# A change to a kernel

A Trainium2 kernel in raw Bass. Each change is traced through the code before it is run; then its result is given, and at the end why.

## The inputs

From the reference program:

~~~python
D_MODEL = 1024
BATCH = 1
SEQ = 1024
DEPTH = 1
DEC_BATCH = 8
DEC_SEQ = 1
PAST_LEN = 2048
PAGE_SIZE = 128
H_A = 4
HD_A = 64
G_B = 4
CHUNK_B = 128
W_B = 256
H_C = 4
HD_C = 64
DILATED_PAIRS = ((128, 1), (512, 4), (2048, 16))
WINDOW_C = 2048
N_BUCKETS = 32
MAX_DIST = 2048
POOL_WINDOWS = (2, 4, 8, 16)
G_D = 4
C_D = 64
POOL_BUF = 15
N_BRANCH = 4
MIX_W = 256
Q_BLOCK = 128
D_IN = 3 * H_A * HD_A + H_A + 2 * W_B + 3 * H_C * HD_C + G_D * C_D
N_EXPERTS = 16
N_GROUPS = 4
TOP_K = 2
D_EXPERT = 256
ALPHA = (2 * DEPTH) ** 0.25
BETA = (8 * DEPTH) ** -0.25
LN_EPS = 1e-5
NEG_INF = -1e30
kernel_name = 'hybrid_fox_gmlp_dilated_pool_moe_step'
~~~

The reference program's inputs, by name, type and shape:

~~~text
x_prompt: float32 [1, 1024, 1024]
x_sample: float32 [8, 1, 1024]
cache_k_a: float32 [1, 160, 128, 4, 64]
cache_v_a: float32 [1, 160, 128, 4, 64]
cache_logf_a: float32 [1, 160, 128, 4]
state_k_c: float32 [1, 8, 2048, 4, 64]
state_v_c: float32 [1, 8, 2048, 4, 64]
state_pool_d: float32 [1, 8, 15, 256]
page_table: int32 [8, 16]
w_in: float32 [1, 1024, 2308]
b_forget: float32 [1, 4]
sgu_ln_g: float32 [1, 256]
sgu_ln_b: float32 [1, 256]
w_spatial: float32 [1, 4, 128, 128]
b_spatial: float32 [1, 4, 128]
t5_table: float32 [32, 4]
w_pool: float32 [1, 4, 64, 64]
pool_scale: float32 [1, 256]
w_gate: float32 [1, 1024, 4096]
b_gate: float32 [1, 4, 1024]
w_branch: float32 [1, 4, 256, 1024]
w_out: float32 [1, 1024, 1024]
ln1_g: float32 [1, 1024]
ln1_b: float32 [1, 1024]
w_router: float32 [1024, 16]
b_router: float32 [16]
w1: float32 [1, 16, 1024, 256]
w3: float32 [1, 16, 1024, 256]
w2: float32 [1, 16, 256, 1024]
ln2_g: float32 [1, 1024]
ln2_b: float32 [1, 1024]
~~~

## The kernel

This version passes the check below. Parts that the changes do not touch are left out, as marked.

~~~python
import math
from contextlib import ExitStack
import numpy as np
import concourse.bass as bass
from concourse import mybir
F32 = mybir.dt.float32
F32R = mybir.dt.float32r
I32 = mybir.dt.int32
U32 = mybir.dt.uint32
ALU = mybir.AluOpType
ACT = mybir.ActivationFunctionType
AX = mybir.AxisListType
P = 128
D = 1024
KD = D // P
SEQ = 1024
NT = SEQ // P
# ... lines 18 to 22 left out
H = 4
HD = 64
W = 256
NE = 16
# ... lines 27 to 35 left out
OVER = (2 * TOK - 2) // P
SLOTS = (NE + OVER) * P
TBW = SEQ + P
WM = D + W
# ... lines 40 to 42 left out
RORDER = (8, 0, 1, 2, 3, 4, 5, 6, 7)
# ... lines 44 to 50 left out
def rows(t):
    return P if t < NT else NB
def build(nc, a):
    ctx = ExitStack()
    with ctx:
        names = [0]
        BASE = 16512
        def at(off, shape, dt=F32):
            names[0] += 1
            return ctx.enter_context(placed(nc, f"b{names[0]}_{off}", shape, dt, BASE + off))
        sems = {}
        GOES_ON = {
            "hid": ("sc", 64), "h": ("sc_free", 64), "hs": ("ex", 64), "htr": ("pv", 16), "hT": ("evicted", 45),
            "xtr": ("proj", 45), "xh": ("pt0", 64), "xl": ("ks", 24), "w13h": ("kq", 24), "w13l": ("dv", 24),
# ... lines 65 to 70 stand in the diff
            name = GOES_ON.get(name, (name, 0))[0]
            if name not in sems:
                sems[name] = ctx.enter_context(nc.semaphore(name))
            return sems[name]
        def N(name, count):
            return GOES_ON[name][1] + count
        TOKB = KD * TOK * 4
        XT, OT, MT, RING = 0, TOKB, 2 * TOKB, 3 * TOKB
        RINGB = TOKB + 8192
        QK = RING + RINGB
        VR = QK + 16384
        PD = VR + 8192
        BI = PD + 8192
        TMP = BI + 16384
# ... lines 85 to 93 left out
        fb = at(BI, [P, H, SEQ])
# ... lines 95 to 99 left out
        s_nat = at(TMP, [P, SW])
        o = TMP + SW * 4
        ident = at(o, [P, P]); o += 512
        nat = at(o, [P, 2, 512]); NAT = o; o += 4096
        PSB = o; o += 8192
# ... lines 105 to 153 left out
        halves = [at(PSB, [P, SEQ]), at(PSB + 4096, [P, SEQ])]
        pbuf = [halves + [at(OT + 2 * (TOKB // 4) + o, [P, SEQ]) for o in (0, 4096)],
                halves + [at(NAT, [P, SEQ]), at(TMP, [P, SEQ])]]
# ... lines 157 to 160 left out
        tb_row = at(PSB, [P, TBW])
        oh_dec = at(OT + 23040, [NBUCK + 1, 4, P])
        t5 = at(OT + 25088, [NBUCK + 1, H])
        bands = at(PSB, [P, 4, 3, P])
        wpb = at(PSB + 6144, [P, 2, P])
        dT = at(RING, [P, 2, TOK])
        sd = at(PSB + 7168, [P, W])
        spool = at(RING + 16384, [P, 16, W])
        ps = ctx.enter_context(nc.psum_tensor("ps", [P, 8, 512], F32))
# ... lines 170 to 173 left out
        wS = [[at(RING + TOKB, [P, 4, 512], F32R), at(PSB, [P, 4, 512], F32R)],
# ... lines 175 to 188 left out
        WIDE = [sum(qt >= 4 for qt, _ in UNITS[:u]) for u in range(2 * len(PAIRS) + 1)]
# ... lines 190 to 199 left out
        STEPS_A = {4: "top", 5: "spread", 7: "total"}
        xH, xL = at(RING, [P, KD, TOK], F32R), at(XT, [P, KD, TOK], F32R)
        oH, oL = at(QK, [P, 4, 2, TOK], F32R), at(OT, [P, 4, 2, TOK], F32R)
        wg, wL = at(BI + 4608, [P, 2, WM + 1]), at(BI + 4608, [P, 2, WM + 1], F32R)
        wH = [at(PSB, [P, WM], F32R), at(RING + TOKB, [P, WM], F32R)]
        assert BI + 4608 + 8 * (WM + 1) <= TMP and 8 * WM // 2 + 512 <= 8192
        sg = at(BI + 256, [P, 2, CH])
        prod = at(BI + 256 + 8 * CH, [P, CH])
        WORDER = RORDER
        BATCHES = ((0, 4), (4, 6), (6, 9))
        DX = D + 4
        wo_raw = [at(OT, [P, KD, 512]), at(XT, [P, KD, 512])]
        wo_lo = [at(OT, [P, KD, 512], F32R), at(XT, [P, KD, 512], F32R)]
        wo_hi = [at(QK, [P, KD, 512], F32R), at(XT + 16384, [P, KD, 512], F32R)]
# ... lines 214 to 220 stand in the diff
        cmp = at(OT + 28672, [P, 20, 4, 4])
        cmp16 = at(OT + 28672, [P, OVER, NE])
        FREE = QK + 28672
        w13_raw = [at(o, [P, 4, 512]) for o in (FREE, FREE + 8192, XT, QK + 8192)]
        w13_hi = [at(XT + 8192 * (1 + j), [P, 4, 512], F32R) for j in range(3)]
        w13_lo = [at(o, [P, 4, 512], F32R) for o in (OT, OT + 8192, QK)]
        w2 = [at(o, [P, 2, D]) for o in (OT + 16384, OT + 24576)]
        w2_lo = at(MT, [P, 2, D], F32R)
        w2_hi = [at(o, [P, 2, D], F32R) for o in (MT + 16384 + 8 * DX, PSB)]
        xg = at(MT + 8192, [P, 2, DX])
        yo = at(MT + 8192 + 8 * DX, [P, 2, D])
        assert 8192 + 8 * DX + 16384 <= TOKB
        xT_hi = [at(QK + 16384, [P, KD, P], F32R), at(QK + 20480, [P, KD, P], F32R)]
        xT_lo = [at(TMP, [P, KD, P], F32R), at(NAT, [P, KD, P], F32R)]
# ... lines 235 to 237 left out
        assert FREE + 20480 <= TMP
        ln2 = at(FREE, [P, 2, D])
        junk = at(OT, [P, D])
        zeros = at(PSB + 4 * WM + 512, [P, DX // 2])
        CLEARED = 16 * 2 * (SLOTS // (2 * P))
        assert SLOTS // (2 * P) == 4 * (KD // 2) and 4 * WM + 512 + 2 * DX <= 8192
        rt = {}
        o = TMP + 4096
        for nm, shape, dt in (("before", [P, P], F32), ("ones2", [P, P], F32), ("valid", [P, 9], F32), ("tileno", [P, OVER], F32),
                              ("brow", [P, 16], F32), ("first", [P, 16], F32), ("base", [P, 16], F32), ("token", [P, 9], F32)):
            rt[nm] = at(o, shape, dt)
            o += 4 * int(np.prod(shape[1:]))
            o += -o % 32
        assert o <= TMP + SW * 4
        o = PSB
        for nm in ("s", "sel", "chosen", "gate", "oh0", "oh1", "rank", "over"):
            rt[nm] = at(o, [P, 9, 16])
            o += 576
        assert o <= PSB + 4 * WM
        o = PSB + 4 * WM + 512
        for nm in ("near", "far", "tmp", "tmp2"):
            rt[nm] = at(o, [P, 9, 16])
            o += 576
        assert o <= PSB + 8192
        o = RING + (NT + 1) * DX * 4
        o += -o % 32
        for nm, shape, dt in (("gsc", [P, 9, 4], F32), ("gin", [P, 9, 4], F32), ("gsum", [P, 9], F32), ("grec", [P, 9], F32), ("g0", [P, 9], F32), ("top", [P, 9], F32),
# ... lines 265 to 267 left out
            rt[nm] = at(o, shape, dt)
            o += 4 * int(np.prod(shape[1:]))
# ... lines 270 to 279 left out
        for j in range(NE - 8):
            QUEUE += [NE + over_order[j], j + 8]
        QUEUE += [NE + j for j in over_order[NE - 8:]]
        NQ = len(QUEUE)
        assert sorted(QUEUE) == list(range(NE + OVER))
        def emit_sp2(sp):
            def merge_weights(first, last):
                with sp.Fori(first // 2, last // 2) as i:
                    for u in range(2):
                        w0 = sp.snap(i * 2 + (1 + u), min_val=1, max_val=4 * KD)
                        src = a["w_merge"][bass.ds(i * 2 + u, 1)].rearrange("a p n -> (a p) n")
                        sp.wait_ge(S("merge_free"), w0)
                        sp.dma_start(wg[:, u, :], src).then_inc(S(f"wg{u}"), 16)
            merge_weights(0, 26)
            sp.wait_ge(S("mb"), 72)
            for k in range(2):
                sp.dma_start(wo_raw[0][:, 4 * k:4 * k + 4, :], a["w_out"][:, 4 * k:4 * k + 4, 0:512]).then_inc(S("wo0"), 16)
            sp.dma_start(wr[:], a["w_router"]).then_inc(S("wo"), 16)
# ... lines 298 to 300 left out
            for nm in ("before", "valid", "tileno", "first", "base", "token"):
                sp.dma_start(rt[nm][:], a[nm]).then_inc(S("rc"), 16)
            sp.dma_start(rt["brow"][:], a["b_router"].to_broadcast([P, NE])).then_inc(S("rc"), 16)
            def load_x(s):
                t = WORDER[s]
                r = rows(t)
# ... lines 307 to 310 left out
            for k in range(2):
                sp.dma_start(wo_raw[1][:, 4 * k:4 * k + 4, :], a["w_out"][:, 4 * k:4 * k + 4, 512:D]).then_inc(S(f"wo1_{k}"), 16)
            xs = a["xs"].rearrange("(t p) c -> t p c", p=P)
            used = {}
            def slots_of(q):
                if QUEUE[q] < NE:
                    return xs[QUEUE[q]]
                t = sp.snap(used[q] * QUEUE[q], min_val=0, max_val=NE + OVER - 1)
                return xs[bass.ds(t, 1)].rearrange("o p c -> (o p) c")
            def expert(q):
                if QUEUE[q] < NE:
                    return a["w13"][QUEUE[q]], a["w2"][QUEUE[q]]
                j = QUEUE[q] - NE
                e = sp.value_load(rt["tei"][0:1, j:j + 1], min_val=0, max_val=NE - 1)
# ... lines 325 to 332 left out
            def load_rows(q):
                if q >= 2:
                    sp.wait_ge(S("xl"), N("xl", 2 * (q - 1)))
                if QUEUE[q] >= NE:
                    j = QUEUE[q] - NE
                    used[q] = sp.value_load(rt["tei"][0:1, OVER + j:OVER + j + 1], min_val=0, max_val=1)
                    sp.wait_ge(S("scat_far"), 16 * 2 * (NT + 1))
                sp.dma_start(xg[:, q % 2, :], slots_of(q), cond=used.get(q)).then_inc(S(f"xg{q % 2}"), 16)
            def store_x1(s):
                t = WORDER[s]
                r = rows(t)
# ... lines 344 to 360 left out
            sp.wait_ge(S("mask"), len(BATCHES))
            sp.wait_ge(S("lg"), NT + 1)
# ... lines 363 to 391 left out
            for s in range(NT + 1):
                t = WORDER[s]
                r = rows(t)
                sp.dma_start(acc[0:r, s, 0:D], a["yd"][t * P:t * P + r, :]).then_inc(S(f"yg{s}"), 16)
            for s in range(NT + 1):
                t = WORDER[s]
                sp.wait_ge(S("y_ready"), s + 1)
                dst = a["y_p"][t * P:(t + 1) * P, :] if t < NT else a["y_s"]
                sp.dma_start(dst, acc[0:rows(t), s, 0:D]).then_inc(S("out"), 16)
# ... lines 401 to 406 left out
        def emit_pe2(pe, mm, tr):
            def mm3(out, hi, lo, mhi, mlo, start, stop):
                mm(out, hi, mhi, start=start, stop=False)
                mm(out, hi, mlo, start=False, stop=False)
                return mm(out, lo, mhi, start=False, stop=stop)
# ... lines 412 to 434 left out
            def y_half(s, n):
                t = WORDER[s]
                r = rows(t)
# ... lines 438 to 449 left out
                    m = mm3(ps[0:r, (s % 2) * 2 + n, :], mring[:, s % 3, k, 0:r], mL[:, k, t * P:t * P + r],
                            wo_hi[n][:, k, :], wo_lo[n][:, k, :], k == 0, k == KD - 1)
                if n == 1:
                    m.then_inc(S("y1"), 1)
            def batch_of(s):
                return sum(s >= b1 for _, b1 in BATCHES)
            def x1_transposes(s):
                r = rows(WORDER[s])
                pe.wait_ge(S("x1"), s + 1)
                if s == 0:
                    pe.wait_ge(S("wo"), 48)
                else:
                    pe.wait_ge(S("x1T"), s)
# ... lines 463 to 484 stand in the diff
            y_half(1, 1)
            for s in range(2, NT + 1):
                y_half(s, 0)
# ... lines 488 to 504 stand in the diff
                u = q % 2
                pe.wait_ge(S(f"xg{u}"), 16 * (q // 2 + 1))
                for half in range(2):
                    if q >= 1:
                        pe.wait_ge(S("xl"), N("xl", 2 * (q - 1) + half + 1))
                    for k in range(4):
                        m = tr(ps[:, 4 + half, k * P:(k + 1) * P], xg[:, u, (4 * half + k) * P:(4 * half + k + 1) * P])
                    m.then_inc(S("xtr"), 1)
            def hidden(q):
                u = q % 2
                if q >= 2:
                    pe.wait_ge(S("h"), N("h", q - 1))
                for half in range(2):
# ... lines 518 to 556 left out
        def emit_act2(act):
# ... lines 558 to 560 left out
            for n in range(4):
                with act.Fori(0, KD // 2) as i:
                    for c in range(2):
                        act.dma_start(xs0[bass.ds(i + 4 * n, 1), c].rearrange("g p n d -> (g p) n d"), z0).then_inc(S("xs0"), 16)
                    for j in range(6):
                        bias = wg[:, j // 3, WM:WM + 1]
# ... lines 567 to 570 left out
            def merged_high(s):
                t = WORDER[s]
                r = rows(t)
                if s >= 3:
                    act.wait_ge(S("y1"), s - 2)
                act.copy(mring[:, s % 3, :, 0:r], mT[:, :, t * P:t * P + r]).then_inc(S("mhi"), 1)
            act.wait_ge(S("merged"), 1)
            merged_high(1)
            for k in range(KD):
                act.wait_ge(S(f"wo1_{k // 4}"), 16)
                act.copy(wo_hi[1][:, k, :], wo_raw[1][:, k, :]).then_inc(S("wo1h"), 1)
            merged_high(2)
            def evict_x1T(s):
# ... lines 584 to 592 stand in the diff
                act.wait_ge(S("zeroed"), 2)
                for s in range(s0, s1):
                    r = rows(WORDER[s])
                    if r < P:
                        act.activation(rt["s"][0:r, s, :], ps[0:r, 6 + b % 2, s * NE:(s + 1) * NE], ACT.Sigmoid)
                        s0 = s + 1
                act.activation(rt["s"][:, s0:s1, :].rearrange("p t e -> p (t e)"), ps[:, 6 + b % 2, s0 * NE:s1 * NE], ACT.Sigmoid
                               ).then_inc(S("score"), 1)
            for s in range(NT + 1):
# ... lines 602 to 607 stand in the diff
                if s + 3 <= NT:
                    merged_high(s + 3)
                if s == 5:
                    scores(0)
                if s == 7:
                    scores(1)
            def w13_high(m):
                if m >= 3:
                    act.wait_ge(S("hid"), N("hid", m - 2))
                act.wait_ge(S(f"w13_{m % 4}"), 16 * (m // 4 + 1))
                act.copy(w13_hi[m % 3][:].rearrange("p k n -> p (k n)"), w13_raw[m % 4][:].rearrange("p k n -> p (k n)")
                         ).then_inc(S("w13h"), 1)
            def rows_high(q):
# ... lines 621 to 623 left out
                for half in range(2):
                    act.wait_ge(S("xtr"), N("xtr", 2 * q + half + 1))
                    act.copy(xT_hi[u][:, 4 * half:4 * half + 4, :].rearrange("p k r -> p (k r)"), ps[:, 4 + half, :]
# ... lines 627 to 632 left out
            def h_evict(q):
# ... lines 634 to 636 left out
                act.copy(hT_hi[:, q % 2].rearrange("p f r -> p (f r)"), ps[:, 6 + q % 2, 0:2 * P]).then_inc(S("hT"), 1)
            def out_low(q):
                u = q % 2
                act.wait_ge(S("dna"), N("dna", q + 1))
                act.wait_ge(S("xl"), N("xl", 2 * (q + 1)))
                if q >= 2:
                    act.wait_ge(S(f"ys{u}"), 16 * (q // 2))
                act.activation(yo[:, u, 0:512], ps[:, 2, :], ACT.Copy, scale=gt[:, q % 4, 1:2]).then_inc(S("ya"), 1)
                act.wait_ge(S("down"), N("down", q + 1))
                act.activation(yo[:, u, 512:D], ps[:, 3, :], ACT.Copy, scale=gt[:, q % 4, 1:2]).then_inc(S("yb"), 1)
            def w2_high(q):
                act.wait_ge(S(f"w2_{q % 2}"), 16 * (q // 2 + 1))
                if q == 1:
                    act.wait_ge(S("far"), 1)
                elif q >= 2:
# ... lines 652 to 660 stand in the diff
            rows_high(1)
            w13_high(3)
            w2_high(0)
            silu(0)
            h_evict(0)
            for q in range(NQ):
                if q + 2 < NQ:
                    w13_high(2 * q + 4)
                if q + 1 < NQ:
                    silu(q + 1)
                if q + 2 < NQ:
                    rows_high(q + 2)
                    w13_high(2 * q + 5)
# ... lines 674 to 677 left out
            for s in range(NT + 1):
                r = rows(WORDER[s])
# ... lines 680 to 691 left out
        def emit_dve2(dve, link, last_norm):
            dve.sem_inc(S("mp"), 2)
            def split_weights(g, wait, high_done):
                dve.wait_ge(S(f"wg{g}"), wait)
                dve.tensor_copy(wH[g][:], wg[:, g, 0:WM]).then_inc(S("wsplit"), 1)
                dve.wait_ge(S("wsplit"), high_done)
                dve.tensor_tensor(wL[:, g, 0:WM], wg[:, g, 0:WM], wH[g][:].bitcast(F32), ALU.subtract
# ... lines 699 to 739 left out
            def first_tile(chunks):
                t = WORDER[0]
                r = rows(t)
# ... lines 743 to 746 left out
            split_out_weights(KD - 2, KD - 1)
            split_out_weights(KD - 1, KD)
            first_tile(slice(0, KD - 1))
            merge_weight(KD // 2 - 1, 3, 1, True)
            dve.sem_inc(S("merged"), 1)
            first_tile(slice(KD - 1, KD))
            def merged_low(s):
                t = WORDER[s]
                r = rows(t)
                dve.wait_ge(S("mhi"), s)
                m = mT[:, :, t * P:t * P + r]
                dve.tensor_tensor(mL[:, :, t * P:t * P + r], m, mring[:, s % 3, :, 0:r].bitcast(F32), ALU.subtract).then_inc(S("mlo"), 1)
            merged_low(1)
# ... lines 760 to 765 stand in the diff
            link(dve.memset(rt["s"][:], 0.0))
            dve.sem_inc(S("zeroed"), 1)
            for k in range(KD):
                dve.wait_ge(S("wo1h"), k + 1)
                dve.tensor_tensor(wo_lo[1][:, k, :], wo_raw[1][:, k, :], wo_hi[1][:, k, :].bitcast(F32), ALU.subtract
                                  ).then_inc(S("wo1s"), 1)
            merged_low(2)
            R = rt
            def normed(s):
                r = rows(WORDER[s])
                dve.wait_ge(S(f"xin{s % 2}"), 16 * (s // 2 + 1))
                dve.wait_ge(S("y1"), s + 1)
                z = acc[0:r, s, 0:D]
# ... lines 779 to 804 left out
            def per_expert(v, n):
                return v.rearrange("p (o e) -> p o e", o=1).to_broadcast([P, n, NE])
            def per_token(v, n):
                return v.rearrange("p (t o) -> p t o", o=1).to_broadcast([P, n, NE])
            def choose(b):
                s0, s1 = BATCHES[b]
# ... lines 811 to 813 left out
                dve.wait_ge(S("score"), b + 1)
# ... lines 815 to 818 left out
                link(dve.tensor_reduce(cho4, cmp[:, 0:4 * n], AX.X, ALU.add))
                link(dve.tensor_scalar(cho4, cho4, 1.5, None, ALU.is_lt))
                link(dve.tensor_tensor(R["tmp"][:, sl], R["sel"][:, sl], R["chosen"][:, sl], ALU.mult))
                link(dve.tensor_reduce(R["gsc"][:, sl].rearrange("p t g -> p (t g)"),
                                       R["tmp"][:, sl].rearrange("p t (g e) -> p (t g) e", g=4), AX.X, ALU.add))
                ranks(R["gsc"][:, sl])
                link(dve.tensor_reduce(R["gin"][:, sl], cmp[:, 0:n], AX.X, ALU.add))
# ... lines 826 to 832 left out
                link(dve.tensor_reduce(R["top"][:, sl], R["tmp"][:, sl], AX.X, ALU.max))
                link(dve.tensor_tensor(R["oh0"][:, sl], R["tmp"][:, sl], per_token(R["top"][:, sl], n), ALU.is_equal))
                link(dve.tensor_tensor(R["oh1"][:, sl], R["chosen"][:, sl], R["oh0"][:, sl], ALU.subtract))
                link(dve.tensor_tensor(R["gate"][:, sl], R["s"][:, sl], R["chosen"][:, sl], ALU.mult))
                link(dve.tensor_reduce(R["gsum"][:, sl], R["gate"][:, sl], AX.X, ALU.add))
                link(dve.tensor_tensor(R["gate"][:, sl], R["gate"][:, sl], R["oh0"][:, sl], ALU.mult))
                link(dve.tensor_reduce(R["g0"][:, sl], R["gate"][:, sl], AX.X, ALU.add))
                link(dve.tensor_scalar(R["grec"][:, sl], R["gsum"][:, sl], 1e-30, ALPHA, ALU.max, ALU.mult))
                link(dve.reciprocal(R["grec"][:, sl], R["grec"][:, sl]))
                link(dve.tensor_tensor(R["gsum"][:, sl], R["gsum"][:, sl], R["g0"][:, sl], ALU.subtract))
                link(dve.tensor_tensor(R["g0"][:, sl], R["g0"][:, sl], R["gsum"][:, sl], ALU.subtract))
                dve.tensor_tensor(acc[:, sl, D], R["g0"][:, sl], R["grec"][:, sl], ALU.mult)
                dve.tensor_tensor(acc[:, sl, D + 1], R["gsum"][:, sl], R["grec"][:, sl], ALU.mult)
                link(dve.tensor_copy(acc[:, sl, D + 2], R["top"][:, sl]))
            def place(b):
# ... lines 848 to 855 stand in the diff
                dve.tensor_scalar(R["over"][:, sl], R["rank"][:, sl], P - 0.5, None, ALU.is_gt)
                link(dve.tensor_tensor(R["near"][:, sl], R["rank"][:, sl], per_expert(R["base"][:], n), ALU.add))
                link(dve.scalar_tensor_tensor(R["tmp"][:, sl], R["over"][:, sl], 1e6, R["near"][:, sl], ALU.mult, ALU.add))
                pick(R["tmp"], R["slotS"], sl)
                dve.sem_inc(S("near"), 1)
            def pick(v, to, sl):
                dve.tensor_tensor(R["far"][:, sl], R["oh0"][:, sl], v[:, sl], ALU.mult)
                link(dve.tensor_tensor(R["tmp2"][:, sl], R["oh1"][:, sl], v[:, sl], ALU.mult))
                dve.tensor_reduce(R["slotf"][:, 0, sl], R["far"][:, sl], AX.X, ALU.add)
                link(dve.tensor_reduce(R["slotf"][:, 1, sl], R["tmp2"][:, sl], AX.X, ALU.add))
                link(dve.tensor_copy(to[:, sl, :].rearrange("p t c -> p c t"), R["slotf"][:, :, sl]))
            def overflow():
                ne = R["pre"][:, NT + 1, :]
# ... lines 869 to 879 left out
                link(dve.tensor_reduce(R["te"][:], cmp16[:], AX.X, ALU.add))
                link(dve.tensor_scalar(R["tei"][:, 0:OVER], R["te"][:], float(NE - 1), None, ALU.min))
                link(dve.tensor_scalar(R["tei"][:, OVER:2 * OVER], R["te"][:], NE - 0.5, None, ALU.is_lt))
                dve.tensor_scalar(R["unused"][:], R["te"][:], NE - 0.5, 1e6, ALU.is_gt, ALU.mult)
                link(dve.tensor_scalar(R["first_e"][:], R["te"][:], -1.0, float(NE), ALU.mult, ALU.add))
                dve.sem_inc(S("routed"), 1)
            def far_slots():
                inc = R["inc"][:, 0, :]
                link(dve.tensor_tensor(R["so"][:], inc, R["nt"][:], ALU.subtract))
                link(dve.tensor_scalar(R["so"][:], R["so"][:], float(P), float(NE * P - P), ALU.mult, ALU.add))
# ... lines 890 to 911 left out
            def rows_low(q):
# ... lines 913 to 916 left out
                first = float(NE - e) if e < NE else rt["first_e"][:, e - NE:e - NE + 1]
                dve.tensor_scalar(rt["to"][:, q % 8:q % 8 + 1], xg[:, u, D + 3:D + 4], 0.0 if e < NE else rt["unused"][:, e - NE:e - NE + 1],
# ... lines 919 to 968 left out
            def finish(s):
                r = rows(WORDER[s])
# ... lines 971 to 979 left out
        def emit_pool2(pool):
            def scatter(slots, s, c, bound, sem):
                r = rows(WORDER[s])
                pool.indirect_dma_start(a["xs"], bass.IndirectOffsetOnAxis(rt[slots][0:r, s, c:c + 1], 0), acc[0:r, s, :], None,
                                        bounds_check=bound, oob_is_err=False).then_inc(S(sem), 16)
            pool.wait_ge(S("xs0"), CLEARED)
            for b, (s0, s1) in enumerate(BATCHES):
                pool.wait_ge(S("near"), b + 1)
                pool.wait_ge(S("x1"), s1)
                for s in range(s0, s1):
                    for c in range(2):
                        scatter("slotS", s, c, NE * P - 1, "scat")
            def add_rows(q):
# ... lines 993 to 997 left out
                pool.indirect_dma_start(a["yd"], bass.IndirectOffsetOnAxis(rt["to"][:, q % 8:q % 8 + 1], 0), yo[:, u, :], None,
# ... lines 999 to 1008 left out
        def _(sp):
            sp.dma_start(ident[:], a["ident"]).then_inc(S("ident"), 16)
# ... lines 1011 to 1102 left out
        def _(pe):
            mm = nc.tensor.matmul
            def tr(out, in_, n=P):
                return nc.tensor.transpose(out, in_, ident[0:n, 0:n])
            def project(chunk, t):
# ... lines 1108 to 1115 left out
                r = rows(t)
                for k in range(KD):
                    if t == NT:
                        for g in range(4):
                            c = slice(g * cw // 4, (g + 1) * cw // 4)
                            m = mm(ps[32 * g:32 * g + NB, j % 2, 0:cw // 4], xT[:, k, SEQ:TOK], w_ring[:, n % 2, k, c],
                                   start=(k == 0), stop=(k == KD - 1))
                    elif chunk in SPLIT:
# ... lines 1124 to 1128 left out
                        mm(ps[:, j % 2, :], hi, whi, start=(k == 0), stop=False)
                        mm(ps[:, j % 2, :], hi, wlo, start=False, stop=False)
                        m = mm(ps[:, j % 2, :], lo, whi, start=False, stop=(k == KD - 1))
                        if chunk == "qkc" and t == NT - 1 and k < KD - 1:
                            m.then_inc(S("pk"), 1)
                    else:
                        m = mm(ps[:, j % 2, 0:cw], xT[:, k, t * P:(t + 1) * P], w_ring[:, n % 2, k, 0:cw],
# ... lines 1136 to 1141 left out
            for n, (lo, hi) in enumerate(TB_PARTS):
                for h in range(H):
                    m = mm(ps[32 * h:32 * h + 32, 5 + n, 0:hi - lo], t5[:, h:h + 1].to_broadcast([NBUCK + 1, 32]), oh_rev[:, lo:hi],
                           start=True, stop=True)
            m.then_inc(S("tb_mm"), 1)
            for i in range(4):
                m = mm(ps[:, 4, i * H:(i + 1) * H], oh_dec[:, i, :], t5[:], start=True, stop=True)
            m.then_inc(S("tb_mm"), 1)
            def spatial(g):
# ... lines 1151 to 1156 left out
                mm(ps[:, 6 + g % 2, :].rearrange("p (t c) -> p t c", t=NT), wsp[:, g, :],
                   uv[:, 0:NT, W + 64 * g:W + 64 * g + 64], start=True, stop=True).then_inc(S("band_mm"), 1)
            def ob_transposes(*tiles):
                for t in tiles:
# ... lines 1161 to 1165 left out
                    r = rows(t)
# ... lines 1167 to 1212 left out
            for h in range(H):
                for half in range(2):
                    if n >= 2:
                        pe.wait_ge(S("fb"), n - 1)
                    for q in range(4):
                        m = mm(ps[:, 6 + n % 2, q * P:(q + 1) * P], lf[:, half * 4 + q, h:h + 1].to_broadcast([P, P]), tri_neg[:],
# ... lines 1219 to 1221 left out
                    if n == 2:
                        mm(ps[:, 3, 0:32], ones_neg[:], lpre[:].rearrange("p t h -> p (t h)"), start=True, stop=True).then_inc(S("fb_mm"), 1)
            def attention(br, bias_ready, v_of, side, tail):
                pt_used = [32 * br, 16 * br]
                def scores(u):
# ... lines 1227 to 1230 left out
                    for c in range(0, L, 512):
                        e = min(L, c + 512)
                        for hh in range(2):
                            lo = 64 * hh
                            bank = 2 * hh + (c // 512 if qt >= 4 else u % 2)
                            m = mm(ps[:, bank, 0:e - c], qT[lo:lo + 64, hp, qt * P:(qt + 1) * P], kT[lo:lo + 64, hp, c:e],
# ... lines 1237 to 1239 left out
                    if br == 0:
                        for hh in range(2):
                            bank = 2 * hh + ((L - 1) // 512 if qt >= 4 else u % 2)
                            w = (L - P) % 512
                            mm(ps[:, bank, w:w + P], ident[:], causal[:], start=False, stop=True).then_inc(S("sc"), 1)
# ... lines 1245 to 1259 left out
                def values(i):
# ... lines 1261 to 1263 left out
                    for a_ in range(2):
                        for hh in range(2):
                            col = 4 * (i % 2) + 2 * a_ + hh
                            mm(ps[64 * hh:64 * hh + 64, 6, W + a_ * P:W + (a_ + 1) * P], arec[:, col:col + 1].to_broadcast([P, 64]), ident[:],
# ... lines 1268 to 1272 left out
                    for k in range(2 * j + 2):
                        lo = 0 if k <= 2 * j else P
                        for hh in range(2):
                            m = mm(ps[64 * hh:64 * hh + 64, 6, lo:2 * P], v_of(k, 2 * hp + hh), pT_of(br, hh)[:, k, lo:2 * P],
# ... lines 1277 to 1289 left out
            def bias_a():
                pe.wait_ge(S("fb"), 8)
# ... lines 1292 to 1294 left out
                mm(ps[:, 5, 0:32], trisA[:], ltot[:], start=True, stop=True).then_inc(S("lsuf"), 1)
# ... lines 1296 to 1298 left out
            def side_a(i):
# ... lines 1300 to 1304 left out
                elif step == "spread":
                    pe.wait_ge(S("pt_free1"), 2 * WIDE[2 * i + 2])
                    pe.wait_ge(S("dmc"), 1)
                    mm(ps[:, 5, 0:32], mcol[0:32, 0:1].to_broadcast([32, P]), ident[0:32, 0:32],
                       start=True, stop=True).then_inc(S("dmb"), 1)
                elif step == "total":
                    pe.wait_ge(S("pt_free1"), 2 * WIDE[2 * i + 2])
                    pe.wait_ge(S("dsum"), 1)
                    mm(ps[:, 5, 0:32], ones[:], dsum[:], start=True, stop=True).then_inc(S("dtot"), 1)
# ... lines 1314 to 1317 left out
            def spread(br):
                pe.wait_ge(S("dmc"), br + 1)
                mm(ps[:, 6, P:P + 32], mcol[0:32, 0:1].to_broadcast([32, P]), ident[0:32, 0:32],
                   start=True, stop=True).then_inc(S("dmb"), 1)
            def total(br):
                pe.wait_ge(S("dsum"), br + 1)
                mm(ps[:, 6, 2 * P:2 * P + 32], ones[:], dsum[:], start=True, stop=True).then_inc(S("dtot"), 1)
            def values_a(s):
# ... lines 1326 to 1331 left out
                for r in range(nr):
                    a_, g = half * 8 + r, r % 4
                    w = (b * 17 + a_) * H
                    m = mm(ps[32 * g:32 * g + 32, 2 + b % 2, 0:W], pA[:, w:w + 32], kv[:, half, r, :],
                           start=(a_ < 4), stop=(a_ >= 13))
                m.then_inc(S("dv"), 1)
            def values_of_c(b, half):
# ... lines 1339 to 1342 left out
                for r in range(4):
                    w = (b * 4 + r) * H
                    m = mm(ps[32 * r:32 * r + 32, 5, half * W:(half + 1) * W], pC[:, w:w + 32], values_c(b)[:, r, :], start=True, stop=True)
                m.then_inc(S("dv"), 1)
            def heads_out(br, bank):
                pe.wait_ge(S("vo"), N("vo", NB * (br + 1)))
                for b in range(NB):
                    for f in range(2):
                        m = mm(ps[:, bank, 384 + 2 * (NB * f + b):386 + 2 * (NB * f + b)], vo[:, b, f * P:(f + 1) * P], sel[:, 2 * f:2 * f + 2],
                               start=True, stop=True)
                m.then_inc(S("heads"), 1)
            steps = {"top_c": lambda: top(1), "spread_c": lambda: spread(1), "total_c": lambda: total(1)}
# ... lines 1355 to 1373 left out
            for g in range(4):
# ... lines 1375 to 1378 left out
                mm(pg[:, 1:NT, :], bands[:, g, 1, :], vp[:, 1:NT, col], start=True, stop=False)
                mm(pg[:, 1:NT, :], bands[:, g, 2, :], vp[:, 0:NT - 1, col], start=False, stop=True)
                mm(pg[:, 0, :], bands[:, g, 0, :], vp[:, 0, col], start=True, stop=True).then_inc(S("band_mm"), 1)
            heads_out(0, 6)
            pe.wait_ge(S("dn"), 5)
            for t in range(NT + 1):
# ... lines 1385 to 1388 left out
                r = rows(t)
# ... lines 1390 to 1394 left out
            for f in range(2):
                for c in range(3):
                    n = f * 3 + c
                    if n >= 2:
                        pe.wait_ge(S("oDn"), n - 1)
                    mm(ps[:, n % 2, 0:CH], wpb[:, f, :], dT[:, f, c * CH:(c + 1) * CH],
                       start=True, stop=True).then_inc(S("po_mm"), 1)
            def bias_c():
                pe.wait_ge(S("tb_in"), 64)
                pe.wait_ge(S("oDn"), 6)
# ... lines 1405 to 1414 left out
            emit_pe2(pe, mm, tr)
        @block.scalar
        def _(act):
            def evict(chunk, t):
                j = pj_index(chunk, t)
                act.wait_ge(S("proj"), j + 1)
                r = rows(t)
                src = ps[0:r, j % 2, :]
                if t == NT:
                    q = CHUNKS[chunk][1] // 4
                    if chunk == "vfa":
                        act.wait_ge(S("cleared"), 2)
                        act.copy(fa[0:NB, NT, :], ps[96:96 + NB, j % 2, q - H:q])
                    for g in range(4):
# ... lines 1429 to 1431 left out
                        else:
                            m = act.copy(s_nat[0:NB, SC[chunk] + g * q:SC[chunk] + (g + 1) * q], src)
# ... lines 1434 to 1439 left out
                if chunk in ("qka", "qkc"):
# ... lines 1441 to 1445 left out
                    act.copy(nat[:, t % 2, :], src).then_inc(S("evicted"), 1)
                elif chunk == "vfa":
# ... lines 1448 to 1450 left out
                    act.copy(va[:, t, :], src[:, 0:W])
                    act.copy(fa[:, t, :], src[:, W:W + H]).then_inc(S("evicted"), 1)
                else:
# ... lines 1454 to 1456 left out
                    act.copy(vp[:, t, :], src).then_inc(S("evicted"), 1)
            def x_high(chunk, t):
# ... lines 1459 to 1463 left out
                act.copy(xS[chunk != "uv"][t % 2][:], xT[:, :, t * P:(t + 1) * P]).then_inc(S("ph"), 1)
            def w_high(chunk):
# ... lines 1466 to 1468 left out
                for k in range(KD):
# ... lines 1470 to 1474 left out
                    act.copy(w_part(chunk, k), w_ring[:, n % 2, k, :]).then_inc(S("ph"), 1)
# ... lines 1476 to 1485 left out
            for n, (lo, hi) in enumerate(TB_PARTS):
                m = act.copy(tb_row[:, lo:hi], ps[:, 5 + n, 0:hi - lo])
            m.then_inc(S("tb_src"), 1)
            act.wait_ge(S("tb_mm"), 2)
            act.copy(bC[:].rearrange("p s h -> p (s h)"), ps[:, 4, 0:16]).then_inc(S("tb_src"), 1)
# ... lines 1491 to 1503 left out
            def values_out(b):
                act.wait_ge(S("dv"), 2 * b + 2)
                act.copy(vo[:, b, :], ps[:, 2 + b % 2, 0:W]).then_inc(S("vo"), 1)
            def attention(br):
# ... lines 1508 to 1514 left out
                def blocks(u, hh):
# ... lines 1516 to 1520 left out
                    act.copy(pT_of(br, hh)[:, 0:nb, u % 2 * P:u % 2 * P + P],
                             ps[:, (4, 7)[hh], 0:nb * P].rearrange("p (k r) -> p k r", r=P)).then_inc(S("pt_free0"), 1)
                def high_blocks(u, hh):
                    qt, hp = UNITS[u]
                    if qt >= 4:
                        act.wait_ge(S("pt1"), 16 * br + 2 * WIDE[u] + hh + 1)
                        act.copy(pT_of(br, hh)[:, 4:qt + 1, P:2 * P],
# ... lines 1528 to 1574 left out
            for n in range(6):
                f, c = n // 3, n % 3
                act.wait_ge(S("po_mm"), n + 1)
                act.activation(oT[:, 3, f, c * CH:(c + 1) * CH], ps[:, n % 2, 0:CH], ACT.Copy,
                               scale=psc[:, f:f + 1]).then_inc(S("oDn"), 1)
            act.wait_ge(S("oDn"), 6)
# ... lines 1581 to 1584 left out
        def _(dve):
# ... lines 1586 to 1623 left out
            for i, t in enumerate(TILE_ORDER):
                r = rows(t)
# ... lines 1626 to 1637 left out
            for t in range(NT, -1, -1):
                r = rows(t)
# ... lines 1640 to 1653 left out
            def to_oT(n_branch, sem_in, sem_out):
                for t in range(NT + 1):
                    r = rows(t)
# ... lines 1657 to 1662 left out
            def self_score(br, lo):
                link(dve.tensor_tensor(sd[0:NB, :], s_nat[0:NB, lo:lo + W], s_nat[0:NB, lo + W:lo + 2 * W], ALU.mult))
                link(dve.tensor_reduce(selfs[0:NB, br, :], sd[0:NB, :].rearrange("p (h d) -> p h d", h=H), AX.X, ALU.add))
# ... lines 1666 to 1668 left out
            link(dve.tensor_reduce(sel[:], ident[:].rearrange("p (g j) -> p j g", g=4)[:, 0:H, :], AX.X, ALU.add))
# ... lines 1670 to 1681 left out
            def key_sums(s):
                b, half = s // 2, s % 2
                dve.wait_ge(S("kq"), s + 1)
                dve.tensor_reduce(sA[:, b, half * 8:half * 8 + 8, :], kq[half][:].rearrange("p r (h d) -> p r h d", h=H),
                                  AX.X, ALU.add).then_inc(S("ks"), 1)
            def key_sums_c(b):
                dve.wait_ge(S("kq"), 16 + b + 1)
                dve.tensor_reduce(sC[:, b, 0:3, :], kc[:, b % 2].rearrange("p r (h d) -> p r h d", h=H),
                                  AX.X, ALU.add).then_inc(S("ks"), 1)
# ... lines 1691 to 1722 left out
            for n in range(8):
# ... lines 1724 to 1726 left out
                dve.tensor_tensor(fb[:, n // 2, (n % 2) * 512:(n % 2) * 512 + 512].rearrange("p (t r) -> p t r", r=P),
                                  ps[:, 6 + n % 2, :].rearrange("p (t r) -> p t r", r=P),
                                  first.rearrange("p (t o) -> p t o", o=1).to_broadcast([P, 4, P]), ALU.add).then_inc(S("fb"), 1)
# ... lines 1730 to 1805 left out
            def softmax_step(step):
                if step == "top":
                    dve.wait_ge(S("dmx_tr"), 1)
                    dve.tensor_reduce(mcol[0:32, :], ps[0:32, 5, 0:P], AX.X, ALU.max).then_inc(S("dmc"), 1)
# ... lines 1810 to 1813 left out
                elif step == "total":
# ... lines 1815 to 1817 left out
            def side_a(u):
# ... lines 1819 to 1831 left out
                elif u == 7:
                    dve.wait_ge(S("selfd0"), N("selfd0", 16))
                    link(dve.tensor_scalar(sA[:, :, 16, :], sA[:, :, 16, :], SCALE, None, ALU.mult))
                    dve.tensor_reduce(mx[:, 0:32].rearrange("p (b h) -> p b h", b=NB), sA[:].rearrange("p b r h -> p b h r"),
                                      AX.X, ALU.max).then_inc(S("dmx"), 1)
                elif u == 14:
                    dve.wait_ge(S("dex"), 1)
                    dve.tensor_reduce(dsum[:].rearrange("p (b h) -> p b h", b=NB), sA[:].rearrange("p b r h -> p b h r"),
                                      AX.X, ALU.add).then_inc(S("dsum"), 1)
# ... lines 1841 to 1844 left out
            last_a = attention(0, lambda h, qt: fb[:, h, 0:P * (qt + 1)], side_keys)
# ... lines 1846 to 1854 left out
            def decode_softmax(br, s, steps):
# ... lines 1856 to 1858 left out
                dve.tensor_reduce(mxv, v, AX.X, ALU.max).then_inc(S("dmx"), 1)
                steps[0]()
                dve.wait_ge(S("dmx_tr"), br + 1)
                dve.tensor_reduce(mcol[0:32, :], ps[0:32, 6, 0:P], AX.X, ALU.max).then_inc(S("dmc"), 1)
# ... lines 1863 to 1869 left out
                dve.tensor_reduce(dsum[:].rearrange("p (b h) -> p b h", b=NB), v, AX.X, ALU.add).then_inc(S("dsum"), 1)
# ... lines 1871 to 1895 left out
            for g, w in enumerate(WINDOWS):
                v = spool[0:NB, 16 - w:16, 64 * g:64 * g + 64].rearrange("p w c -> p c w")
                link(dve.tensor_reduce(sd[0:NB, 64 * g:64 * g + 64], v, AX.X, ALU.add))
# ... lines 1899 to 1914 left out
        def _(pool):
# ... lines 1916 to 2008 left out
def placed(nc, name, shape, dt, offset):
    class _C:
        def __enter__(self):
            return nc.alloc_sbuf_tensor_at(name, shape, dt, offset=offset, align_bytes=16)
        def __exit__(self, *_):
            return False
    return _C()
def buckets(dist):
    exact, longest = NBUCK // 2, 2048
    d = np.maximum(dist, 1).astype(np.float32)
    large = exact + (np.log(d / exact) / np.log(longest / exact) * (NBUCK - exact)).astype(np.int32)
    large = np.minimum(large, NBUCK - 1)
    return np.where(dist < exact, dist, large).astype(np.int32)
def constants():
    f = np.float32
    i, j = np.arange(P)[None, :], np.arange(P)[:, None]
    c = {"ident": np.eye(P, dtype=f), "tri_neg": -(j <= i).astype(f), "tri_after": (j > i).astype(f),
         "tril_T": (j <= i).astype(f), "causal": np.where(i <= j, 0, NEG).astype(f), "before": (j < i).astype(f)}
    rev = np.zeros((NBUCK + 1, TBW), f)
    for u in range(TBW):
        d = SEQ - 1 - u
        n = sum(0 <= d <= w and d % s == 0 for w, s in DILATED)
        if n:
            rev[buckets(np.array(d)), u] = 1
        rev[NBUCK, u] = math.log(n) if n else NEG
    dec = np.zeros((NBUCK + 1, 4, P), f)
    for n, (w, s) in enumerate(DILATED):
        dec[buckets(w - s * np.arange(P)), n, np.arange(P)] = 1
# ... lines 2037 to 2039 left out
    bands = np.zeros((P, 4, 3, P), f)
    for g, w in enumerate(WINDOWS):
        near = (j <= i) & (j > i - w)
        bands[:, g, 0] = np.where(near, 1 / np.minimum(w, i + 1), 0) - (i == j)
        bands[:, g, 1] = np.where(near, 1 / w, 0) - (i == j)
        bands[:, g, 2] = np.where(j - P > i - w, 1 / w, 0)
    p = np.arange(P)
    c |= {"oh_rev": rev, "oh_dec": dec, "bands": bands, "new_mask": np.where(p == 0, 0, NEG).astype(f)[:, None],
          "row_group": np.stack([p % 8 * 2, p % 8 * 2 + 1, p % 8, p * 0], 1).astype(f),
          "valid": np.concatenate([(p < NB)[:, None], np.ones((P, NT))], 1).astype(f),
          "tileno": np.tile(np.arange(OVER, dtype=f), (P, 1)), "first": np.tile(np.arange(NE, 0, -1, dtype=f), (P, 1)),
          "base": np.tile(P * np.arange(NE, dtype=f), (P, 1)),
          "token": (np.array(RORDER)[None, :] * P + p[:, None] - 4096).astype(f)}
    return c
def split_k(w):
    return w.reshape(-1, P, w.shape[-1]).transpose(1, 0, 2)
# ... lines 2056 to 2058 left out
SHAPES = {"y_p": (1, SEQ, D), "y_s": (NB, 1, D), "k_a_p": (1, 1, NT, P, H, HD), "v_a_p": (1, 1, NT, P, H, HD),
          "lf_p": (1, 1, NT, P, H), "k_a_s": (1, NB, 1, H, HD), "v_a_s": (1, NB, 1, H, HD), "lf_s": (1, NB, 1, H),
          "k_c_p": (1, 1, SEQ, H, HD), "v_c_p": (1, 1, SEQ, H, HD), "k_c_s": (1, NB, 1, H, HD),
          "v_c_s": (1, NB, 1, H, HD), "pool_p": (1, 1, 15, W), "pd_s": (1, NB, 1, W), "vb_s": (1, NB, 1, W)}
SCRATCH = {"s_dram": ((NB, SW), F32), "self_dram": ((2, NB * H), F32), "tb_dram": ((H, P * TBW), F32), "xs": ((SLOTS, D + 4), F32),
           "yd": ((TOK, D), F32)}
def lay_out(v):
    v = {k: np.asarray(x) for k, x in v.items()}
    x = np.concatenate([v["x_prompt"].reshape(SEQ, D), v["x_sample"].reshape(NB, D)])
    n_pool = v["cache_k_a"].shape[1]
    wg = v["w_gate"][0].reshape(KD, P, 4, KD, P).transpose(2, 3, 1, 0, 4).reshape(4, KD, P, -1)
    bg = v["b_gate"][0].reshape(4, KD, P)[..., None]
    wb = v["w_branch"][0].reshape(4, 2, P, KD, P).transpose(0, 3, 2, 1, 4).reshape(4, KD, P, -1)
# ... lines 2072 to 2078 stand in the diff
        "w_spatial_00": v["w_spatial"][0][:, 0, 0][None], "b_spatial_0": v["b_spatial"][0][:, 0][None],
        "b_forget": v["b_forget"], "sgu_ln_g": v["sgu_ln_g"], "sgu_ln_b": v["sgu_ln_b"], "t5_table": v["t5_table"],
        "ln1_g": v["ln1_g"], "ln1_b": v["ln1_b"], "ln2_g": v["ln2_g"], "ln2_b": v["ln2_b"],
        "b_router": v["b_router"][None], "cache_k": v["cache_k_a"].reshape(n_pool * 16, -1),
        "cache_v": v["cache_v_a"].reshape(n_pool * 16, -1), "cache_lf": v["cache_logf_a"].reshape(n_pool * 8, -1),
        "state_k": v["state_k_c"].reshape(NB, PAST, W), "state_v": v["state_v_c"].reshape(NB, PAST, W),
        "state_pool": v["state_pool_d"][0], "page_rep": np.repeat(v["page_table"], 8, axis=1),
    }
    return {k: np.ascontiguousarray(x) for k, x in (arrays | constants()).items()}
def kernel(**inputs):
    from concourse import bacc
    from concourse.bass_utils import run_bass_kernel_spmd
    nc = bacc.Bacc("TRN2", target_bir_lowering=False, num_devices=1)
# ... lines 2092 to 2100 left out
    return tuple(got[f"out_{k}"].reshape(SHAPES[k]) for k in OUTS)
~~~

## The check

Each version is built for the chip and then run in the instruction-level simulator with its race detector on. The run must end, and the outputs must be finite and agree with the reference within bounds. A version can fail by a data race, a semaphore race, a deadlock, NaN or inf, wrong values, a read of memory that it has not written, or a refusal by the build. The simulator fills memory that was never written with NaN and refuses most reads of bytes that still belong to an earlier tile.

## Change 1, to the kernel above

~~~diff
--- before.py
+++ after.py
@@ -65,6 +65,7 @@
             "w2h": ("sgd", 96), "w2l": ("wsplit", 64), "hl": ("mlo", 10), "dna": ("tb_mm", 2), "down": ("tb_src", 2), "ya": ("obT", 9), "yb": ("dT", 9),
             "kc0": ("kdma0", 128), "kc1": ("kdma1", 128), "self": ("wsp_m", 4), "selfs": ("tbl", 48), "selfd0": ("ident", 16), "selfd1": ("cst", 352),
             "vc0": ("vdma0", 128), "vc1": ("lfg", 128), "vc2": ("vdma1", 256),
+            "plg": ("po_mm", 6), "lgT": ("oDn", 6), "sel16": ("fb", 8),
             "vc3": ("qd0", 128), "os": ("softplus", 2), "x2": ("v_done", 1), "vo": ("lpre", 1), "heads": ("ltot", 1),
         }
         def S(name):
@@ -214,7 +215,9 @@
         mL = at(MT, [P, KD, TOK], F32R)
         mring = at(QK + 16384, [P, 3, KD, P], F32R)
         ln1 = [at(TMP, [P, D]), at(NAT, [P, D])]
-        wr = at(PSB + 4 * WM, [P, KD, NE])
+        wr = at(TMP + 6144, [P, KD, 32])
+        lgT = at(PSB + 4 * WM, [P, P])
+        sel16 = at(PSB + 8128, [P, NE])
         acc = at(RING, [P, NT + 1, DX])
         xin = at(OT + 16384, [P, 2, D])
         x1T = at(OT + 24576, [P, KD, P])
@@ -463,22 +466,30 @@
                 for k in range(KD):
                     m = tr(ps[:, 4 + k // 4, (k % 4) * P:(k % 4) * P + r], acc[0:r, s, k * P:(k + 1) * P], r)
                 m.then_inc(S("x1tr"), 1)
+            def part_logits(s):
+                r = rows(WORDER[s])
+                pe.wait_ge(S("x1T"), s + 1)
+                for k in range(KD):
+                    g = k % 4
+                    m = mm(ps[32 * g:32 * g + 32, 6 + batch_of(s) % 2, 384:384 + r], wr[:, k, :], x1T[:, k, 0:r],
+                           start=(k < 4), stop=(k >= 4))
+                m.then_inc(S("plg"), 1)
             def logits(s):
                 r = rows(WORDER[s])
-                pe.wait_ge(S("x1T"), s + 1)
+                pe.wait_ge(S("lgT"), N("lgT", s + 1))
+                if s == 0:
+                    pe.wait_ge(S("sel16"), N("sel16", 1))
                 if s == BATCHES[2][0]:
                     pe.wait_ge(S("near"), 1)
-                for k in range(KD):
-                    m = mm(ps[0:r, 6 + batch_of(s) % 2, s * NE:(s + 1) * NE], x1T[:, k, 0:r], wr[:, k, :],
-                           start=(k == 0), stop=(k == KD - 1))
-                m.then_inc(S("lg"), 1)
+                mm(ps[0:r, 6 + batch_of(s) % 2, s * NE:(s + 1) * NE], lgT[:, 0:r], sel16[:], start=True, stop=True
+                   ).then_inc(S("lg"), 1)
             def positions(b):
                 s0, s1 = BATCHES[b]
                 pe.wait_ge(S("mask"), b + 1)
                 m_ = rt["chosen"][:, s0:s1, :].rearrange("p t e -> p (t e)")
                 w = NE * (s1 - s0)
-                mm(ps[:, 6 + b % 2, 256:256 + w], rt["before"][:], m_, start=True, stop=True)
-                mm(ps[:, 6 + b % 2, 384:384 + w], rt["ones2"][:], m_, start=True, stop=True).then_inc(S("pos"), 1)
+                mm(ps[:, 6 + b % 2, 144:144 + w], rt["before"][:], m_, start=True, stop=True)
+                mm(ps[:, 6 + b % 2, 256:256 + w], rt["ones2"][:], m_, start=True, stop=True).then_inc(S("pos"), 1)
             y_half(0, 0)
             y_half(1, 0)
             y_half(0, 1)
@@ -488,17 +499,23 @@
                 if s == 2:
                     x1_transposes(0)
                 else:
-                    logits(s - 2)
+                    if s == 3:
+                        logits(0)
+                    part_logits(s - 2)
                 if s == 7:
                     pe.wait_ge(S("rc"), 112)
                     positions(0)
                 y_half(s, 1)
                 if s == 2:
-                    logits(0)
+                    part_logits(0)
+                else:
+                    logits(s - 2)
                 x1_transposes(s - 1)
+            part_logits(NT - 1)
+            positions(1)
             logits(NT - 1)
-            positions(1)
             x1_transposes(NT)
+            part_logits(NT)
             logits(NT)
             positions(2)
             def x_transposes(q):
@@ -584,9 +601,15 @@
                 r = rows(WORDER[s])
                 act.wait_ge(S("x1tr"), s + 1)
                 if s:
-                    act.wait_ge(S("lg"), s)
+                    act.wait_ge(S("plg"), N("plg", s))
                 act.copy(x1T[:, :, 0:r], ps[:, 4:6, :].rearrange("p a b -> p (a b)").rearrange("p (k r) -> p k r", r=P)[:, :, 0:r]
                          ).then_inc(S("x1T"), 1)
+            def evict_logits(s):
+                r = rows(WORDER[s])
+                act.wait_ge(S("plg"), N("plg", s + 1))
+                if s:
+                    act.wait_ge(S("lg"), s)
+                act.copy(lgT[:, 0:r], ps[:, 6 + sum(s >= b1 for _, b1 in BATCHES) % 2, 384:384 + r]).then_inc(S("lgT"), 1)
             def scores(b):
                 s0, s1 = BATCHES[b]
                 act.wait_ge(S("lg"), s1)
@@ -602,6 +625,7 @@
                 if s == 2:
                     evict_x1T(0)
                 if s >= 2:
+                    evict_logits(s - 2)
                     evict_x1T(s - 1)
                 act.wait_ge(S("var"), s + 2)
                 act.activation(rv[:, 1:2], rv[:, 0:1], ACT.Sqrt).then_inc(S("sd"), 1)
@@ -652,9 +676,11 @@
                     act.wait_ge(S("down"), N("down", q - 1))
                 act.copy(w2_hi[q % 2][:].rearrange("p k n -> p (k n)"), w2[q % 2][:].rearrange("p k n -> p (k n)")
                          ).then_inc(S("w2h"), 1)
+            evict_logits(NT - 1)
             w13_high(0)
             w13_high(1)
             evict_x1T(NT)
+            evict_logits(NT)
             scores(2)
             w13_high(2)
             rows_high(0)
@@ -760,6 +786,7 @@
             dve.memset(rt["ones2"][:], 1.0)
             dve.memset(rv[:], 1.0)
             dve.memset(epsb[:], EPS / ALPHA ** 2)
+            dve.tensor_reduce(sel16[:], ident[:].rearrange("p (g j) -> p j g", g=4)[:, 0:NE, :], AX.X, ALU.add).then_inc(S("sel16"), 1)
             dve.wait_ge(S("rc"), 112)
             dve.tensor_copy(acc[:, :, D + 3], rt["token"][:])
             dve.memset(rt["pre"][:, 0, :], 0.0)
@@ -848,8 +875,8 @@
                 s0, s1 = BATCHES[b]
                 n, sl = s1 - s0, slice(s0, s1)
                 dve.wait_ge(S("pos"), b + 1)
-                inside = ps[:, 6 + b % 2, 256:256 + NE * n].rearrange("p (t e) -> p t e", e=NE)
-                total = ps[:, 6 + b % 2, 384:384 + NE * n].rearrange("p (t e) -> p t e", e=NE)
+                inside = ps[:, 6 + b % 2, 144:144 + NE * n].rearrange("p (t e) -> p t e", e=NE)
+                total = ps[:, 6 + b % 2, 256:256 + NE * n].rearrange("p (t e) -> p t e", e=NE)
                 for j in range(n):
                     link(dve.tensor_tensor(R["pre"][:, s0 + j + 1, :], R["pre"][:, s0 + j, :], total[:, j, :], ALU.add))
                 link(dve.tensor_tensor(R["rank"][:, sl], inside, R["pre"][:, sl], ALU.add))
@@ -2072,7 +2099,7 @@
     w13 = np.concatenate([v[n][0].reshape(NE, KD, P, FE).transpose(0, 2, 1, 3) for n in ("w1", "w3")], -1)
     arrays = {
         "x": x, "xT": split_k(np.ascontiguousarray(x.T)), "w_in": split_k(v["w_in"][0]),
-        "w_merge": np.concatenate([wg, wb, bg], -1).reshape(4 * KD, P, WM + 1), "w_out": split_k(v["w_out"][0]), "w_router": split_k(v["w_router"]),
+        "w_merge": np.concatenate([wg, wb, bg], -1).reshape(4 * KD, P, WM + 1), "w_out": split_k(v["w_out"][0]), "w_router": np.pad(split_k(v["w_router"]), ((0, 0), (0, 0), (0, 32 - NE))),
         "w13": w13.reshape(NE, P, -1), "w2": v["w2"][0].reshape(NE, 2, P, D).transpose(0, 2, 1, 3).reshape(NE, P, -1),
         "pool_scale": v["pool_scale"][0].reshape(2, P).T, "w_pool": v["w_pool"][0],
         "w_spatial": v["w_spatial"][0].transpose(2, 0, 1), "b_spatial": v["b_spatial"][0].T,
~~~

### Trace

1. The diff, in order.
- `GOES_ON` gains `plg` on `po_mm` +6, `lgT` on `oDn` +6 and `sel16` on `fb` +8.
- `wr` moves to TMP+6144 as [P,8,32]. `lgT` [P,P] takes PSB+5120, and `sel16` [P,16] takes PSB+8128.
- PE: `part_logits` writes bank 6 or 7, columns 384 up. `logits` becomes one matmul. `positions` moves to columns 144 and 256.
- The PE order around `y_half` changes.
- ACT: `evict_x1T` waits on `plg`. `evict_logits` is new and is placed in the loop and in the tail.
- DVE: `sel16` is built, and `place` reads columns 144 and 256.
- Host: `w_router` is padded to 32 columns.

2. Can a borrowed semaphore be met by the wrong increment? `po_mm` gets six increments from PE and is awaited up to 6 by ACT; `plg` continues from PE to 7..15. `oDn` gets six from ACT and `lgT` continues from ACT. `fb` gets eight from DVE (`for n in range(8)`) and `sel16` is the ninth, also from DVE. No printed entry of the map borrows these three names, and each printed wait on a base name stays within its base count. The counts hold.

3. Space. `rt` from TMP+4096 takes 512+512, then 36→64, 16·4=64, 64, 64, 64, 36→64, ending at TMP+5504. `wr` occupies 6144..7168, clear of it and of `ln1[0]` (TMP..4096). It lies where `s_nat` was, and its DMA still follows `mb` ≥ 72. `lgT` takes exactly the 512 bytes of the former `wr`. `zeros` ends at 5632+2056=7688 and the four `near`..`tmp2` tiles end at 7936, below `sel16` at 8128..8192. `w2_hi[1]` later covers both `lgT` and `sel16`. ACT waits `far` before it writes that tile; the DVE lines that raise `far` are partly left out. No overlap shows.

4. Arithmetic. For k=0..3 the matmuls start quadrants 0..3, and k=4..7 add to the same quadrants. The Trainium skill's PSUM page says `first_mm` clears bits in the bank for the written quadrants only, so the four groups do not clear one another, and no other matmul falls between the eight. Each writes 32 partitions by r columns, with `wr` as the 32-column stationary operand. `sel16[p,j]` is the sum over g of `ident[p,32g+j]`, which is 1 when p%32 = j. Thus `lgT.T @ sel16` adds the four partial sums into [r,16]. With s=0, r=8: columns 384:392 are written on all 128 partitions, copied, and read with M=8. The values are right.

5. Columns in a bank: logits end at 9·16=144; `inside` takes 144..208 at most, `total` 256..320, partials 384..512. No two share bytes. A later start clears bits and leaves finished data.

6. Single buffers. `evict_x1T(s)` waits `plg` s, so `x1T` has been read. `evict_logits(s)` waits `lg` s, so `lgT` has been read. `logits(s)` waits `lgT` s+1. `x1_transposes(s)` waits `x1T` s, so banks 4 and 5 are drained. These close.

7. PE order by hand.
- s=2: tr(0), y, part(0), tr(1).
- s=3: logits(0), part(1), y, logits(1), tr(2).
- s=5: part(3), y, logits(3), tr(4).
- s=7: part(5) on bank 7, positions(0) on bank 6, y, logits(5), tr(6).
- s=8: part(6) on bank 6, y, logits(6), tr(7).
- Tail: part(7), positions(1), logits(7), tr(8), part(8), logits(8), positions(2).

ACT trip 5 does evict_logits(3), evict_x1T(4), then scores(0) at `lg` ≥ 4. Trip 8 does evict_logits(6), evict_x1T(7); the tail evicts 7, then x1T(8), then 8. Each ACT copy waits on a PE step whose own waits are already served, so no cycle appears in the printed lines.

8. Are bank users kept apart? ACT's read of a partial is followed on that bank by `logits(s)`, which waits `lgT`. scores(0) reads bank 6, and positions(0) waits `mask` 1 behind it. Bank 7 behaves alike for scores(1) and positions(1). These pairs close.

9. One more reader of bank 6 is DVE: `place(0)` reads `ps[:, 6, 144:...]` and `ps[:, 6, 256:...]` after `pos` 1 and ends with `dve.sem_inc(S("near"), 1)`. Batch 2 returns to bank 6 at s=6. The guard `if s == BATCHES[2][0]: pe.wait_ge(S("near"), 1)` is in `logits`. Before the change, `logits(6)` was the first batch-2 write to that bank. Now `part_logits(6)` comes first, at the head of trip 8, and its only wait is `x1T` ≥ 7.

10. Does `x1T` ≥ 7 imply that `place(0)` is done? It comes from evict_x1T(6), behind tr(6), which waits `x1` ≥ 7, that is `normed(6)`. `normed(6)` needs `y1` 7, met on PE trip 6, before positions(0) is even issued on trip 7. No printed dependency puts place(0) ahead of `x1` 7. The DVE call order of `normed`, `choose` and `place` is left out. A place(0) ahead of normed(6) would order it; a place(0) after normed(6) or normed(7) would not. `y_half(8,0)` writes bank 0, not bank 6, and its waits are left out. The explicit `near` wait in the passing kernel, whose columns were also disjoint, points to the later position.

11. In that case PE writes 384:512 of bank 6, all four quadrants, while DVE reads 144..320 of the same bank. The PSUM page says two engines on one bank and quadrant collide even at disjoint columns. `logits(6)` waits too late to help.

12. Weighing: values, space, counts and progress close. The open item is the unguarded return of `part_logits(6)` to bank 6 while `place(0)` may still read it. The omitted DVE order could still close it. The forecast is a PSUM bank conflict reported as a data race.

Verdict before the run: it fails with a data race (chance of passing: 27 in 100).

### Result

The version failed with a data race.

~~~text
PsumBankConflict: PSUM bank conflict (core 0): PE WRITE(ps) and the earlier DVE READ(ps) both use PSUM bank 6, partitions 0-31, and nothing orders them: the earlier instruction is DVE instruction #855 and engine PE is only synchronized with DVE instructions through #850.
Prior Instruction I-11231 : DVE TensorTensor wait:S[dve_chain]>=176 out=[dt.float32@b164_204688_212_set:[[144, 128], [1, 64]]] in=[dt.float32@ps_set+3216:[[4096, 128], [1, 64]], dt.float32@b176_136672_224_set:[[160, 128], [1, 64]]] op=AluOpType.add  update:S[dve_chain]++1
Current Instruction I-5658 :  PE Matmult wait:S[x1T]>=7 out=[dt.float32@ps_set+3456:[[4096, 32], [1, 128]]] in=[dt.float32@b119_57600_167_set:[[1024, 128], [1, 128]], dt.float32@b114_195584_162_set:[[256, 128], [1, 32]]] start_tensor_calc=True stop_tensor_calc=False tile_size=(128, 32) tile_position=(0, 0) 
~~~

## Trying a fix

Steps 9 to 11 found it: the Matmult waiting `x1T` >= 7 at ps+3456 is `part_logits(6)`, column 384; DVE #855 at ps+3216 is the `rank` add of `place(0)`, column 144. PE is synchronized only through #850. The `near` wait must precede that first write.

~~~diff
--- before.py
+++ after.py
@@ -470,4 +470,6 @@
                 r = rows(WORDER[s])
                 pe.wait_ge(S("x1T"), s + 1)
+                if s == BATCHES[2][0]:
+                    pe.wait_ge(S("near"), 1)
                 for k in range(KD):
                     g = k % 4
@@ -480,6 +482,4 @@
                 if s == 0:
                     pe.wait_ge(S("sel16"), N("sel16", 1))
-                if s == BATCHES[2][0]:
-                    pe.wait_ge(S("near"), 1)
                 mm(ps[0:r, 6 + batch_of(s) % 2, s * NE:(s + 1) * NE], lgT[:, 0:r], sel16[:], start=True, stop=True
                    ).then_inc(S("lg"), 1)
~~~

With the wait moved, `part_logits(6)` follows all reads of `place(0)`, and `evict_logits(6)` follows through `plg`. The wait stands before `y_half(8, 1)`, where the passing kernel had it, and `positions(0)` is issued a trip earlier, so no cycle is expected. No count or space changes. What remains is a fault later in the run, such as a left-out tile over `wr` or `sel16`, which the early stop could have hidden. Chance of passing: 86 in 100.

The patched version passed the check.

The run confirms that `near` before `part_logits(6)` gives an order that the check accepts, with no second fault behind it; the patched version was not run on a chip. The patch cures the fault by moving the wait within PE's queue, and `logits(6)` still follows it. No part of the change is given up, only the overlap of `part_logits(6)`, and of `y_half(8, 1)` behind it, with the end of `place(0)`.

## Why change 1 failed

The rule that decides the case is the PSUM page's: two engines are kept apart by bank and quadrant, so disjoint columns do not help. In the passing kernel `logits(6)` was the first batch-2 write to the bank and carried the `near` wait itself, which protected the reads of `place(0)`.

A chip would be harmed if the accesses overlapped: the PSUM page reports `PSUM_COLLISION`, status 1004 and wrong read data. That is not run for this kernel.

The trace in hindsight. The forecast was right. Steps 9 to 11 decided it. Step 10 rested on the left-out DVE call order; the message settles that doubt, since the `place(0)` read lies beyond what `x1T` >= 7 covers. In the patched version `evict_logits(6)` waits on `plg`, which `part_logits(6)` raises only behind `near`.

To carry over. When a change puts a new matmul ahead of the one that carries a bank-reuse wait, check that the new first write is ordered after the other engines' earlier accesses to the same PSUM bank and quadrant, even at disjoint columns.
